# A change to a kernel

A Trainium2 kernel in raw Bass. Each change is traced through the code before it is run; then its result is given, and at the end why.

## The inputs

From the reference program:

~~~python
D_MODEL = 1024
BATCH = 1
SEQ = 256
DEPTH = 2
DEC_BATCH = 8
DEC_SEQ = 4
PAST_LEN = 1024
PAGE_SIZE = 128
N_HEADS = 16
N_KV_HEADS = 4
HEAD_DIM = D_MODEL // N_HEADS
Q_PER_KV = N_HEADS // N_KV_HEADS
IDX_HEADS = 16
IDX_DIM = 64
TOPK_MAX = 256
Q_BLOCK = 128
ATTN_SCALE = HEAD_DIM ** -0.5
INDEX_SCALE = (IDX_HEADS ** -0.5) * (IDX_DIM ** -0.5)
Q_COLS = N_HEADS * HEAD_DIM
KV_COLS = N_KV_HEADS * HEAD_DIM
QI_COLS = IDX_HEADS * IDX_DIM
IN_SPLITS = (Q_COLS, KV_COLS, KV_COLS, QI_COLS, IDX_DIM, IDX_HEADS)
IN_COLS = Q_COLS + 2 * KV_COLS + QI_COLS + IDX_DIM + IDX_HEADS
SSM_GROUP = 16
SSM_GROUPS = D_MODEL // SSM_GROUP
SSM_STATE = 64
DT_MIN = 0.001
DT_MAX = 0.1
D_FF = 2816
N_EXPERTS = 8
TOP_K_EXPERTS = 2
D_FF_EXPERT = 2816
N_ATTN_LAYERS = (DEPTH + 1) // 2
N_SSM_LAYERS = DEPTH // 2
RMS_EPS = 1e-6
kernel_name = "dsa_s5_hybrid_decode_step"
~~~

## The kernel

This version passes the check below. Parts that the changes do not touch are left out, as marked.

~~~python
import math
import numpy as np
import concourse.bass as bass
from concourse import mybir
P = 128
F32, F32R, BF16, I32 = mybir.dt.float32, mybir.dt.float32r, mybir.dt.bfloat16, mybir.dt.int32
ALU, ACT, AX = mybir.AluOpType, mybir.ActivationFunctionType, mybir.AxisListType
D, KD = 1024, 8
TP, NB, TS = 256, 8, 4
NS = NB * TS
T = TP + NS
BLK = [(0, 128), (128, 128), (256, NS)]
NPG, PG = 8, 128
PAST = NPG * PG
NKEY = PAST + NS
POOL = 80
H, G, HD = 16, 4, 64
TOPK_P, TOPK_S = 64, 256
IDX_SCALE = (16 ** -0.5) * (64 ** -0.5)
ATT_SCALE = HD ** -0.5
FF, NF = 2816, 22
NE = 8
SJ = 32
L = 128
EPS = 1e-6
NEG, GONE = -1.0e30, -3.0e38
CAP = 128
ROUNDS = 3
CH, UNIT, RING = 1024, 3072, 6
U_IN, U_WO, U_GU, U_DN, U_S5 = 0, 7, 10, 25, 33
# ... lines 31 to 36 stand in the diff
SLOT_USES = [len(range(s, NF, MSLOTS)) for s in range(MSLOTS)]
Y_BANKS = (0, 1, 2, 3, 4, 7)
def layout(parts):
    at, n = {}, 0
    for name, size in parts:
        at[name] = (n, size)
        n += size
    return at, n
CONST, NCONST = layout([("ident", 128), ("ones", 128), ("pair", 128), ("iota", 128), ("before", 128),
                        ("nc01", 512), ("wsel", 128), ("nmask", 32)])
CONSTB, NCONSTB = layout([("negid", 128), ("rows", 512)])
PARAM, NPARAM = layout([("g0", 8), ("g1", 8), ("g2", 8), ("g3", 8), ("gq", 1), ("dskip", 8), ("gk", 64),
                        ("gki", 64), ("br", 8), ("are", 32), ("aim", 32), ("ldt", 32), ("wr", 64)])
S5P, NS5P = layout([("bre", 512), ("bim", 512), ("s0", 512)])
A_CONST = 0
A_CONSTB = A_CONST + NCONST
A_PARAM = A_CONSTB + NCONSTB // 2
A_X = A_PARAM + NPARAM
A_XN = A_X + KD * T
# ... lines 56 to 62 stand in the diff
B_Q = B_KI + T
B_QB = B_Q + KD * T
B_KT = B_QB + NB * 64
B_KN = B_KT + 2 * T
B_VN = B_KN + 768
B_KIN = B_VN + 768
B_ST = B_KIN + 432
B_KV = B_ST + 128
B_PB = B_KV + 8192
N_PB = 4448
B_SC = B_PB + N_PB
B_SEL = B_SC + NKEY
B_SCP = B_SEL + NKEY // 2
B_SELP = B_SCP + 512
B_END = B_SELP + 256
D_H = A_PH
# ... lines 79 to 85 stand in the diff
S_S5P = S_XS + 2 * SJ * 32
S_END = S_S5P + NS5P
S_U = A_PH
S_AB = S_U + KD * T
S_G = S_AB + 1024
S_GS = S_G + 512
S_PO = S_GS + 512
# ... lines 93 to 95 left out
M_XN = A_PH
M_RT = M_XN + 3 * D
N_RT = 640
M_S = M_RT + N_RT
M_SG = M_S + 3 * CAP
M_ST = M_SG + 3 * CAP
M_SI = M_ST + T
M_H = M_SI + 2 * CAP
# ... lines 104 to 110 stand in the diff
def build(nc, dr):
    up = lambda n: (n + 31) // 32 * 32
    arena_at = up(nc.sbuf_base)
    arena = nc.alloc_sbuf_tensor("arena", [P, A_END], F32)
    ring_at = up(nc.sbuf_base)
# ... lines 116 to 121 stand in the diff
    counts = nc.alloc_sbuf_tensor("counts", [1, 1], I32)
    ps = nc.alloc_psum_tensor("ps", [P, 8, 512], F32)
    def v(off, *dims):
        n = math.prod(dims)
        a = arena[:, off:off + n]
        if len(dims) == 1:
            return a
        names = "abcdef"[:len(dims)]
        return a.rearrange(f"p ({' '.join(names)}) -> p {' '.join(names)}", **dict(zip(names, dims)))
# ... lines 131 to 137 left out
    def const(name):
# ... lines 139 to 146 left out
    ident, ones, pairsum, iota, before = (const(x) for x in ("ident", "ones", "pair", "iota", "before"))
# ... lines 148 to 153 left out
    x, xn, rstd = v(A_X, KD, T), v(A_XN, KD, T), v(A_RS, T)
    qi, qib = v(B_QI, KD, TP), v(B_QIB, NB, 2, 8, TS)
    kit, q, qb = v(B_KI, T), v(B_Q, KD, T), v(B_QB, NB, 2, 2, G, TS)
    kt = v(B_KT, 2, T)
    kn, vn, kin = v(B_KN, 3, 256), v(B_VN, 3, 256), v(B_KIN, 3, 144)
    st = v(B_ST, 128)
    kidx = v(B_KV, NB, PAST)
# ... lines 161 to 165 left out
    sc = v(B_SC, NKEY)
    sel = vb(B_SEL, NKEY)
    scp = v(B_SCP, 2, TP)
    selp = vb(B_SELP, 2, TP)
    hT, sg = v(D_H, NF, T), v(D_SG, 2, T)
    cs = v(D_CS, 2, SJ, L)
    ct = v(S_CT, 3, SJ, 32)
    bt = v(S_BT, 2, KD, 128)
    xs = v(S_XS, 2, SJ, NS)
# ... lines 175 to 179 left out
    xnat = v(M_XN, 3, D)
# ... lines 181 to 185 left out
    xg_hi, xg_lo, ht_hi, ht_lo = (part(x, k) for x, k in (("xg_hi", KD), ("xg_lo", KD), ("ht_hi", 2), ("ht_lo", 2)))
    wg_hi, wd_hi = part("wg_hi", 2), part("wd_hi", 2)
# ... lines 188 to 191 left out
    def sp_(i, n=1):
        return v(A_SP + SJ * i, n * SJ)
    (DT, LR, LI, MAG, KK, RED, SINT, COST, ABR, ABI, DEN, FR, FI, T1, T2, T3, T4, T5) = range(18)
    PWR, CARRY, LASTG, FIN, EPSC = 18, 20, 22, 24, 26
    def ringc(n, part):
        return ring[:, n % RING, part * CH:(part + 1) * CH].rearrange("p (k m) -> p k m", k=KD)
    def past_keys(b):
        if b // 2 in (0, 3):
            return v(B_KV + (b % 2) * 4096, 2, PAST)
        return ring[:, KV_SLOTS[b // 2][2 * (b % 2)], 0:2 * PAST].rearrange("p (a k) -> p a k", a=2)
    def past_values(b, j):
        if b // 2 in (0, 3):
            return v(B_KV + (b % 2) * 4096 + 2048 + j * 256, 256)
        slots = KV_SLOTS[b // 2]
# ... lines 206 to 220 stand in the diff
    def moe_slot_lo(s):
        return ring_lo[:, s, :] if s < RING else more_lo[:, s - RING, :]
    block = nc.Block()
    block.__enter__()
    def page(eng, b, j):
        i = b * NPG + j
        return eng.value_load(pages[0:1, i:i + 1], min_val=0, max_val=POOL - 1)
    def kv_place_free(eng, bp):
        if bp == 0:
            eng.wait_ge(S["idx"], 4)
        elif bp == 1:
# ... lines 232 to 244 stand in the diff
            sp.dma_start(ring[:, n % RING, :], dr["wpre"][n]).then_inc(S[f"ld{n % RING}"], 16)
        for n in range(U_WO):
            load_unit(n)
        for b in range(NB):
            if b % 2 == 0:
                kv_place_free(sp, b // 2)
            for j in range(NPG):
                r = page(sp, b, j)
                sp.dma_start(past_keys(b)[:, :, j * PG:(j + 1) * PG],
                             dr["ck"][bass.ds(r, 1)].rearrange("a p c k -> p (a c) k")
                             ).then_inc(S[f"k_in{b // 2}"], 16)
        sp.wait_ge(S["so_mm"], 3)
        for n in range(U_WO, U_WO + 6):
            load_unit(n)
        sp.wait_ge(S["so_mm"], 4)
        sp.dma_start(v(S_S5P, NS5P), dr["s5p"]).then_inc(S["s5p"], 16)
        for n in range(U_WO + 6, U_PRE):
            if n == U_S5 + 1:
                sp.wait_ge(S["tab"], 1)
                sp.dma_start(v(S_CT, 2, SJ, 32), dr["s5c"]).then_inc(S["s5c"], 16)
# ... lines 265 to 290 left out
        for i, (t0, nt) in enumerate(BLK):
            sp.wait_ge(S["fin_c"], 2 * (i + 1))
            sp.dma_start(dr["y"][t0:t0 + nt, :], v(M_XN, 3, D)[0:nt, i, :]).then_inc(S["out"], 16)
        sp.wait_ge(S["out"], 16 * 3)
        sp.wait_ge(S["act"], 16 * ACT_STORES)
    @block.tensor
    def _(pe):
        mm = nc.tensor.matmul
        def unit_in(n):
            pe.wait_ge(S[f"ld{n % RING}"], 16 * (n // RING + 1))
        def norm_sums(i):
            pe.wait_ge(S["sq"], i + 1)
            for k in range(KD):
                m = mm(ps[:, 7, 0:T], ones, xn[:, k, :], start=(k == 0), stop=(k == KD - 1))
            m.then_inc(S["ss"], 1)
        def project(out, chunk, i=None):
            for k in range(KD):
                if i is not None:
# ... lines 309 to 315 stand in the diff
                unit_in(c // 3)
            if c >= 4:
                pe.wait_ge(S["qi_ev"], c - 3)
            m = project(ps[:, c % 4, 0:T], ringc(c // 3, c % 3), 0 if c == 0 else None)
            m.then_inc(S["qi_mm"], 1)
            if c % 3 == 2:
                pe.wait_ge(S["qi_mm"], c + 1)
                pe.sem_inc(S["unit"], 1)
        for i, (t0, nt) in enumerate(BLK):
# ... lines 325 to 327 left out
            m.then_inc(S["ki_mm"], 1)
        pe.wait_ge(S["ki_mm"], 3)
        pe.sem_inc(S["unit"], 1)
        def q_chunk(c):
            n, part = U_IN + (CQ + c) // 3, (CQ + c) % 3
            unit_in(n)
            if c < 4:
                pe.wait_ge(S["qi_ev"], 4 + c + 1)
# ... lines 336 to 340 left out
                pe.sem_inc(S["unit"], 1)
# ... lines 342 to 345 left out
            nc.tensor.transpose(ps[:, 4, t0:t0 + nt], kin[0:nt, i, 0:128], ident[0:nt, 0:nt]).then_inc(S["ki_tr"], 1)
# ... lines 347 to 367 left out
        for part, (c0, nn) in enumerate(((0, 512), (512, 512), (1024, NS))):
# ... lines 369 to 386 left out
        pe.sem_inc(S["unit"], 2)
        for hf in range(2):
# ... lines 389 to 478 left out
        def s_values(bp):
            pe.wait_ge(S["sl_n"], bp + 1)
            pr = prob[bp % 2]
            for gi, blocks in enumerate(((0, 1, 2, 3), (4, 5, 6, 7), (8,))):
# ... lines 483 to 491 left out
                m.then_inc(S["st_mm"], 1)
            pe.wait_ge(S["st_c"], 3 * bp + 3)
            pe.wait_ge(S[f"v_in{bp}"], 16 * 2 * NPG)
            pt = probt[bp % 2]
            for b2 in range(2):
                for p in range(2):
                    col = 64 * b2 + 32 * p
                    o = ps[:, 3 * (bp % 2) + 2, 128 + col:128 + col + 32]
                    for j in range(9):
                        nk = 128 if j < 8 else NS
                        w = past_values(2 * bp + b2, j)[:, p * 128:(p + 1) * 128] if j < 8 else vn[0:NS, 2, p * 128:(p + 1) * 128]
                        m = mm(o, w, pt[0:nk, j, col:col + 32], start=(j == 0), stop=(j == 8))
            m.then_inc(S["so_mm"], 1)
        for bp in (0, 2):
            s_logits(bp)
            s_logits(bp + 1)
            s_values(bp)
            s_values(bp + 1)
        pe.wait_ge(S["so"], 4)
# ... lines 511 to 520 stand in the diff
        norm_sums(1)
        for f in range(NF):
# ... lines 523 to 532 stand in the diff
                    pe.sem_inc(S["unit"], 1)
        for mch in range(8):
            n = U_DN + mch
            unit_in(n)
            if mch >= 2:
                pe.wait_ge(S["dn"], mch - 1)
            w = ring[:, n % RING, 0:NF * 128].rearrange("p (k m) -> p k m", k=NF)
            for f in range(NF):
                if mch == 0:
                    pe.wait_ge(S["h"], f + 1)
                m = mm(ps[:, 6 + mch % 2, 0:T], w[:, f, :], hT[:, f, :], start=(f == 0), stop=(f == NF - 1))
            m.then_inc(S["dn_mm"], 1)
            pe.wait_ge(S["dn_mm"], mch + 1)
            pe.sem_inc(S["unit"], 1)
# ... lines 547 to 556 stand in the diff
                pe.sem_inc(S["unit"], 1)
        pe.wait_ge(S["bd"], 1)
        for part in range(2):
            if part:
                pe.wait_ge(S["bd"], 2)
            for mch in range(8):
                m = nc.tensor.transpose(ps[:, 2 * part + mch // 4, (mch % 4) * 128:(mch % 4) * 128 + 128],
                                        nbd[:, 4 * mch:4 * mch + 4].rearrange("p a b c -> p (a b c)"), ident)
            m.then_inc(S["bt_mm"], 1)
        pe.wait_ge(S["u"], 8)
        pe.wait_ge(S["bt"], 2)
        pe.wait_ge(S["ctn"], 1)
        def s_in(i):
# ... lines 570 to 572 left out
            if i >= 4:
                pe.wait_ge(S["pin"], i - 3)
            if i >= SJ + 4:
                pe.wait_ge(S["xs"], i - SJ - 3)
# ... lines 577 to 580 left out
        def s_out(i):
# ... lines 582 to 591 left out
            mm(o, ct[:, 1, j, :], pb[:, 0, :], start=False, stop=True).then_inc(S["y_mm"], 1)
# ... lines 593 to 597 left out
        pe.wait_ge(S["hs"], 1)
        for mch in range(8):
            for qd in range(4):
                j = 4 * mch + qd
                o = ps[32 * qd:32 * qd + 32, 6, mch * NS:(mch + 1) * NS]
                mm(o, ct[:, 0, j, :], xs[:, 0, j, :], start=True, stop=False)
                m = mm(o, ct[:, 1, j, :], xs[:, 1, j, :], start=False, stop=True)
        m.then_inc(S["ys_mm"], 1)
        pe.wait_ge(S["z"], 16)
        pe.wait_ge(S["zs"], 1)
        for mch in range(8):
            if mch >= 2:
                pe.wait_ge(S["glu"], mch - 1)
# ... lines 611 to 618 stand in the diff
        norm_sums(3)
        pe.wait_ge(S["xn"], 32)
        for i, (t0, nt) in enumerate(BLK):
            for k in range(KD):
                m = mm(ps[0:nt, 6, i * 8:i * 8 + 8], xn[:, k, t0:t0 + nt], wr[:, k, :], start=(k == 0), stop=(k == KD - 1))
        m.then_inc(S["rl_mm"], 1)
        for i, (t0, nt) in enumerate(BLK):
            for hf in range(2):
                b = 2 * i + hf
                if b == 0:
                    pe.wait_ge(S["glu"], 8)
                for k in range(4):
                    m = nc.tensor.transpose(ps[0:nt, b, k * 128:(k + 1) * 128], xn[:, 4 * hf + k, t0:t0 + nt], ident)
                m.then_inc(S["xt_mm"], 1)
        pe.wait_ge(S["route"], 1)
# ... lines 634 to 640 left out
        m.then_inc(S["pos_mm"], 1)
        def gather(n):
            pe.wait_ge(S["mS"], n + 1)
            for k in range(KD):
# ... lines 645 to 647 left out
                if k % 4 == 3:
                    m.then_inc(S["mg_mm"], 1)
        def expert(n):
            pe.wait_ge(S["xg_lo"], n * 2 + 2)
            def gate_up(j):
                if j == 2:
                    pe.wait_ge(S["macc"], n * 8 + 5)
                if j > 2:
                    pe.wait_ge(S["mh"], n * NF + (j - 2))
# ... lines 657 to 663 stand in the diff
                    mm(o, xg_hi[:, k, :], lo[:, c], start=False, stop=False)
                    m = mm(o, xg_lo[:, k, :], wg_hi[:, j % 2, c], start=False, stop=(k == KD - 1))
                m.then_inc(S["mgu"], 1)
            def turn(j):
                pe.wait_ge(S["mh"], n * NF + (j + 1))
                if j >= 2:
                    pe.wait_ge(S["ht_lo"], n * NF + (j - 1))
                nc.tensor.transpose(ps[:, 5 + j % 2, 0:CAP], he[:, j % 2, :], ident).then_inc(S["ht_mm"], 1)
            def down(j):
                pe.wait_ge(S["ht_lo"], n * NF + (j + 1))
                pe.wait_ge(S["wd_lo"], n * NF + (j + 1))
                if j == 0:
                    pe.wait_ge(S["macc"], n * 8 + 7)
                lo = moe_slot_lo(j % MSLOTS)[:, 2 * CH:3 * CH]
# ... lines 678 to 683 left out
                m.then_inc(S["unit"], 1)
# ... lines 685 to 707 left out
        pe.wait_ge(S["cnt"], 1)
# ... lines 709 to 712 left out
        pe.wait_ge(S["moe_end"], 1)
        for i, (t0, nt) in enumerate(BLK):
            for hf in range(2):
# ... lines 716 to 718 left out
                m.then_inc(S["fin_mm"], 1)
    @block.scalar
    def _(act):
        a = nc.scalar.activation
        cp = nc.scalar.copy
        eps = sp_(EPSC)[:, 0:1]
        def norm(i):
            a(xn.rearrange("p a b -> p (a b)"), x.rearrange("p a b -> p (a b)"), ACT.Square).then_inc(S["sq"], 1)
            act.wait_ge(S["ss"], i + 1)
# ... lines 728 to 735 stand in the diff
        act.wait_ge(S["s5a"], 1)
        a(sp_(MAG), sp_(LR), ACT.Exp).then_inc(S["s5b"], 1)
        act.wait_ge(S["s5a"], 2)
        a(sp_(SINT), sp_(RED), ACT.Sin)
        a(sp_(COST), sp_(T1), ACT.Sin).then_inc(S["s5b"], 1)
        act.wait_ge(S["z_bd"], 1)
        for c in range(8):
            act.wait_ge(S["qi_mm"], c + 1)
            b = ps[:, c % 4, :]
            cp(qi[:, c, :], b[:, 0:TP])
# ... lines 746 to 748 left out
            m.then_inc(S["qi_ev"], 1)
        for i, (t0, nt) in enumerate(BLK):
            act.wait_ge(S["ki_mm"], i + 1)
            if i:
                act.wait_ge(S["ki_ev"], i)
            cp(kin[0:nt, i, 0:64], ps[0:nt, 4 + i, 0:64])
            a(kin[0:nt, i, 128:144], ps[0:nt, 4 + i, 64:80], ACT.Copy, scale=IDX_SCALE)
            a(st[0:nt, 16:80], ps[0:nt, 4 + i, 0:64], ACT.Square, accum_out=st[0:nt, i:i + 1]).then_inc(S["ki_ev"], 1)
# ... lines 757 to 779 left out
        for hf in range(2):
# ... lines 781 to 808 left out
        def p_exp(i):
# ... lines 810 to 817 left out
            for g in range(G):
                m = a(v(B_PB + (i % 2) * 1024, G, 256)[:, g, 0:nk],
                      ps[:, 2 * (i % 2) + g // 2, (g % 2) * 256:(g % 2) * 256 + nk], ACT.Exp,
                      bias=stt[:, 4 + g:5 + g], scale=ATT_SCALE, accum_out=stt[:, 8 + g:9 + g])
# ... lines 822 to 833 left out
        def s_exp(bp):
            act.wait_ge(S["sl_mx"], bp + 1)
            if bp == 0:
                act.wait_ge(S["po_mm"], 8)
            if bp >= 2:
                act.wait_ge(S["st_mm"], 3 * (bp - 1))
            b = ps[:, 3 * (bp % 2):3 * (bp % 2) + 3, :].rearrange("p a b -> p (a b)")
            stt = st[:, 64 + 16 * (bp % 2):80 + 16 * (bp % 2)]
            a(prob[bp % 2], b[:, 0:NKEY], ACT.Exp, bias=stt[:, 1:2], scale=ATT_SCALE, accum_out=stt[:, 2:3]
              ).then_inc(S["sl_e"], 1)
        def s_turn(bp):
            for gi in range(3):
                k = 3 * bp + gi
                act.wait_ge(S["st_mm"], k + 1)
                if gi == 0 and bp >= 2:
                    act.wait_ge(S["so_mm"], bp - 1)
                pt = probt[bp % 2].rearrange("p a b -> p (a b)")
                if gi < 2:
                    cp(pt[:, gi * 512:gi * 512 + 512], ps[:, 6 + k % 2, :]).then_inc(S["st_c"], 1)
                else:
                    cp(pt[0:NS, 1024:1152], ps[0:NS, 6 + k % 2, 0:128]).then_inc(S["st_c"], 1)
        for bp in (0, 2):
            s_exp(bp)
# ... lines 857 to 874 stand in the diff
            cp(bt[:, part].rearrange("p a b -> p (a b)"),
               ps[:, 2 * part:2 * part + 2, :].rearrange("p a b -> p (a b)")).then_inc(S["bt"], 1)
        for i in range(2 * SJ + 8):
            if SJ <= i < 2 * SJ:
                act.wait_ge(S["pin"], i + 1)
                cp(xs[:, :, i - SJ, :], ps[:, i % 4, 0:2 * (L + NS)].rearrange("p (a t) -> p a t", a=2)[:, :, L:L + NS]
                   ).then_inc(S["xs"], 1)
            k = i - 2
            if 0 <= k < 2 * SJ:
                act.wait_ge(S["gs"], k + 1)
                if k == SJ:
                    act.wait_ge(S["carry"], 1)
                gv = v(S_GS + (k % 2) * 256, 2, L)
                cp(v(A_SP + SJ * LASTG, 2, SJ)[:, :, k % SJ], gv[:, :, L - 1]).then_inc(S["last"], 1)
            zi = i // 4 - 2
            if i % 4 == 3 and 0 <= zi < 16:
                act.wait_ge(S["zin"], zi + 1)
                bk, mch = zi // 8, zi % 8
# ... lines 893 to 899 stand in the diff
            a(v(S_G, 2, T)[:, mch % 2, :], ps[:, 2 + mch % 2, 0:T], ACT.Sigmoid).then_inc(S["gsg"], 1)
        act.dma_start(dr["s5p_out"], v(A_SP + SJ * FIN, 2 * SJ)).then_inc(S["act"], 16)
        for part in range(2):
            act.dma_start(dr["s5s_out"][part], v(S_PO, 2, SJ, NB)[:, part]).then_inc(S["act"], 16)
        act.wait_ge(S["glu"], 8)
        norm(3)
        for b in range(6):
            i, hf = b // 2, b % 2
            nt = BLK[i][1]
            act.wait_ge(S["xt_mm"], b + 1)
            m = cp(xnat[0:nt, i, hf * 512:(hf + 1) * 512], ps[0:nt, b, :])
        m.then_inc(S["xnat"], 1)
        act.wait_ge(S["rexp"], 1)
        lg = v(M_RT, 3, 8)
        for i in range(3):
            m = a(v(M_RT + 48, 3, 8)[:, i, :], lg[:, i, :], ACT.Exp, bias=v(M_RT + 72, 3, 8)[:, i, 0:1])
        m.then_inc(S["rexp"], 1)
        def gathered(n):
            for hf in range(2):
                act.wait_ge(S["mg_mm"], n * 2 + (hf + 1))
                cp(xg_hi[:, 4 * hf:4 * hf + 4, :].rearrange("p a b -> p (a b)"), ps[:, 5 + hf, :]
                   ).then_inc(S["xg_hi"], 1)
        def gate_up_high(n, j):
# ... lines 923 to 929 stand in the diff
            for j in range(NF + 1):
                if j < NF:
                    act.wait_ge(S["mgu"], n * NF + (j + 1))
                    if j > 1:
                        act.wait_ge(S["mh"], n * NF + (j - 1))
                    a(sil[:, j % 2, :], ps[:, j % 3, 0:CAP], ACT.Silu).then_inc(S["msil"], 1)
                if j >= 1:
                    act.wait_ge(S["ht_mm"], n * NF + j)
                    if j >= 3:
                        act.wait_ge(S["unit"], n * NF + (U_PRE + j - 2))
                    cp(ht_hi[:, (j - 1) % 2, :], ps[:, 5 + (j - 1) % 2, 0:CAP]).then_inc(S["ht_hi"], 1)
                if j + 2 < NF:
                    gate_up_high(n, j + 2)
                if j < NF:
                    if j >= 2:
                        act.wait_ge(S["unit"], n * NF + (U_PRE + j - 1))
                    cp(wd_hi[:, j % 2, :], moe_slot(j % MSLOTS)[:, 2 * CH:3 * CH]).then_inc(S["wd_hi"], 1)
                if j == 5:
                    act.wait_ge(S["mSt"], n + 1)
                    cp(gatedT, ps[:, 7, 0:T]).then_inc(S["mStc"], 1)
# ... lines 950 to 958 left out
        for b in range(6):
            i, hf = b // 2, b % 2
            nt = BLK[i][1]
            act.wait_ge(S["fin_mm"], b + 1)
            cp(xnat[0:nt, i, hf * 512:(hf + 1) * 512], ps[0:nt, Y_BANKS[b], :]).then_inc(S["fin_c"], 1)
    @block.vector
    def _(dve):
        V = nc.vector
        chained = [0]
        def link(ins):
            chained[0] += 1
            ins.then_inc(S["dve"], 1)
            dve.wait_ge(S["dve"], chained[0])
        V.memset(sp_(EPSC)[:, 0:1], EPS).then_inc(S["bias"], 1)
        link(V.memset(v(B_KN, B_KV - B_KN), 0.0))
        def norm(i):
            dve.wait_ge(S["rt"], i + 1)
            link(V.reciprocal(rstd, rstd))
# ... lines 977 to 983 stand in the diff
        def ts(o, a_, s1, op0, s2=None, op1=None):
            if op1 is None:
                link(V.tensor_scalar(sp_(o), sp_(a_), s1, None, op0))
            else:
                link(V.tensor_scalar(sp_(o), sp_(a_), s1, s2, op0, op1))
        def reduce_angle(o, src):
            big = 1.5 * 2.0 ** 23
            ts(T2, src, 1.0 / (2 * math.pi), ALU.mult, big, ALU.add)
            ts(T2, T2, big, ALU.subtract)
# ... lines 993 to 999 left out
        dve.wait_ge(S["s5b"], 1)
        link(V.tensor_tensor(sp_(LR), param("are"), sp_(DT), ALU.mult))
        V.tensor_tensor(sp_(LI), param("aim"), sp_(DT), ALU.mult).then_inc(S["s5a"], 1)
        dve.wait_ge(S["s5a"], 1)
# ... lines 1004 to 1006 left out
        dve.sem_inc(S["s5a"], 1)
# ... lines 1008 to 1033 left out
        for b2 in range(2):
            for r in range(2):
                dst = st[0:NS, :].rearrange("p (b r c t) -> p b r c t", b=2, r=2, c=8)[:, b2, r]
# ... lines 1037 to 1057 left out
        for hf in range(2):
# ... lines 1059 to 1064 left out
            dve.sem_inc(S["q_n"], 1)
# ... lines 1066 to 1106 left out
            V.tensor_scalar(stt[:, 4:8], stt[:, 0:4], ATT_SCALE, None, ALU.mult).then_inc(S["pl_mx"], 1)
# ... lines 1108 to 1129 left out
        V.tensor_scalar(sel[0:NS, :], sc[0:NS, :], -2.0e38, None, ALU.is_gt).then_inc(S["sel"], 1)
        def s_max(bp):
            stt = st[:, 64 + 16 * (bp % 2):80 + 16 * (bp % 2)]
            b = ps[:, 3 * (bp % 2):3 * (bp % 2) + 3, :].rearrange("p a b -> p (a b)")
            dve.wait_ge(S["sl_mm"], bp + 1)
            link(V.tensor_reduce(stt[:, 0:1], b[:, 0:NKEY], AX.X, ALU.max, negate=True))
            V.tensor_scalar(stt[:, 1:2], stt[:, 0:1], ATT_SCALE, None, ALU.mult).then_inc(S["sl_mx"], 1)
            dve.wait_ge(S["sl_e"], bp + 1)
            link(V.reciprocal(stt[:, 3:4], stt[:, 2:3]))
            V.tensor_scalar(prob[bp % 2], prob[bp % 2], stt[:, 3:4], None, ALU.mult).then_inc(S["sl_n"], 1)
        def s_done(bp):
            dve.wait_ge(S["so_mm"], bp + 1)
            for r in range(2):
                o = slice(64 * r, 64 * r + 64)
                for b2 in range(2):
                    t0 = TP + (2 * bp + b2) * TS
                    src = ps[o, 3 * (bp % 2) + 2, 128 + 64 * b2:192 + 64 * b2].rearrange(
                        "q (p r g t) -> q p r g t", p=2, r=2, g=G)[:, :, r]
                    dst = xn[o, :, t0:t0 + TS].rearrange("q (p g) t -> q p g t", p=2)
                    m = V.tensor_copy(dst, src)
            m.then_inc(S["so"], 1)
        for bp in (0, 2):
            s_max(bp)
# ... lines 1153 to 1187 stand in the diff
        frb = sp_(FR).unsqueeze(2).broadcast_to([P, SJ, 16])
        fib = sp_(FI).unsqueeze(2).broadcast_to([P, SJ, 16])
        for part in range(2):
            V.tensor_tensor(t1, nbim if part else nbre, frb, ALU.mult)
            link(V.tensor_tensor(t2, nbre if part else nbim, fib, ALU.mult))
            if part:
                dve.wait_ge(S["bt_mm"], 1)
            for g2 in range(2):
                o = slice(64 * g2, 64 * g2 + 64)
                link(V.tensor_tensor(nbd[o, :, g2, :], t1[o], t2[o], ALU.add if part else ALU.subtract))
            dve.sem_inc(S["bd"], 1)
        dve.wait_ge(S["s5c"], 16)
        link(V.tensor_scalar(ct[:, 2], ct[:, 0], -1.0, None, ALU.mult))
        V.tensor_scalar(ct[:, 1], ct[:, 1], -1.0, None, ALU.mult).then_inc(S["ctn"], 1)
        link(V.memset(v(A_SP + SJ * CARRY, 2 * SJ), 0.0))
        carry = v(A_SP + SJ * CARRY, 2, SJ)
# ... lines 1204 to 1221 left out
        def sum_in(i):
            ab, gin = v(S_AB + (i % 2) * 512, 2, 2, L), v(S_G + (i % 2) * 256, 2, L)
# ... lines 1224 to 1227 left out
            V.tensor_tensor(gin[:, 1], ab[:, 0, 1], ab[:, 1, 0], ALU.subtract).then_inc(S["gin"], 1)
        def scan(i):
            j = i % SJ
            gin, gs = v(S_G + (i % 2) * 256, 2, L), v(S_GS + (i % 2) * 256, 2, L)
# ... lines 1232 to 1237 left out
            V.tensor_tensor_scan(gs[:, 1], mg, gin[:, 1], carry[:, 1, j:j + 1], ALU.mult, ALU.add).then_inc(S["gs"], 1)
# ... lines 1239 to 1266 left out
        dve.wait_ge(S["gs"], 2 * SJ)
        for t in range(TS):
            hr, hi = (s0[:, 0], s0[:, 1]) if t == 0 else (xv[:, 0, :, :, t - 1], xv[:, 1, :, :, t - 1])
            for part in range(2):
                V.tensor_tensor(ta, hi if part else hr, abr, ALU.mult)
                link(V.tensor_tensor(tb, hr if part else hi, abi, ALU.mult))
                link(V.tensor_tensor(ta, ta, tb, ALU.add if part else ALU.subtract))
                link(V.tensor_tensor(xv[:, part, :, :, t], xv[:, part, :, :, t], ta, ALU.add))
        dve.sem_inc(S["hs"], 1)
        for zi in range(14, 16):
            z_in(zi)
        dve.wait_ge(S["y_mm"], 64)
        dve.wait_ge(S["po_out"], 64)
        link(V.tensor_copy(v(S_PO, 2, SJ, NB), xv[:, :, :, :, TS - 1]))
        dve.wait_ge(S["ys_mm"], 1)
        dve.wait_ge(S["z"], 16)
# ... lines 1283 to 1289 stand in the diff
            V.tensor_tensor(x[:, mch, :], x[:, mch, :], sgm, ALU.add).then_inc(S["glu"], 1)
        norm(3)
        R = lambda k: v(M_RT + 24 * k, 3, 8)
        lg, selm, ex, mx, gt, eq, comb, pos = (R(k) for k in range(8))
        link(V.memset(v(M_RT, N_RT), 0.0))
        dve.wait_ge(S["rl_mm"], 1)
        for i, (t0, nt) in enumerate(BLK):
            link(V.tensor_tensor(lg[0:nt, i, :], ps[0:nt, 6, i * 8:i * 8 + 8], param("br")[0:nt, :], ALU.add))
# ... lines 1298 to 1308 left out
        V.tensor_tensor(selm, gt, eq, ALU.add).then_inc(S["route"], 1)
        dve.wait_ge(S["route"], 1)
        link(V.tensor_scalar(mx, mx, -1.0, None, ALU.mult))
        dve.sem_inc(S["rexp"], 1)
# ... lines 1313 to 1326 left out
        V.tensor_copy(counts[0:1, 0:1], v(M_RT + 216, 1)[0:1, :]).then_inc(S["cnt"], 1)
        dve.wait_ge(S["cnt"], 1)
        dve.wait_ge(S["act"], 16 * ACT_STORES)
        dve.wait_ge(S["xnat"], 1)
        posr, selr, comr = (v(M_RT + o, 80) for o in (240, 320, 400))
        def select(n):
# ... lines 1333 to 1337 left out
                                    comr[0:nt, bass.ds(c, 1)], ALU.is_equal, ALU.mult)
            m.then_inc(S["mS"], 1)
        def gathered(n):
            for hf in range(2):
                dve.wait_ge(S["xg_hi"], n * 2 + (hf + 1))
                k = slice(4 * hf, 4 * hf + 4)
                V.tensor_tensor(xg_lo[:, k, :], ps[:, 5 + hf, :].rearrange("p (a b) -> p a b", a=4), xg_hi[:, k, :],
# ... lines 1345 to 1354 stand in the diff
            for j in range(NF + 1):
                if j < NF:
                    dve.wait_ge(S["msil"], n * NF + (j + 1))
                    if j >= 2:
                        dve.wait_ge(S["ht_mm"], n * NF + (j - 1))
                    V.tensor_tensor(he[:, j % 2, :], sil[:, j % 2, :], ps[:, j % 3, CAP:2 * CAP], ALU.mult
                                    ).then_inc(S["mh"], 1)
                if j >= 1:
                    dve.wait_ge(S["ht_hi"], n * NF + j)
                    if j >= 3:
                        dve.wait_ge(S["unit"], n * NF + (U_PRE + j - 2))
                    V.tensor_tensor(ht_lo[:, (j - 1) % 2, :], ps[:, 5 + (j - 1) % 2, 0:CAP], ht_hi[:, (j - 1) % 2, :],
                                    ALU.subtract).then_inc(S["ht_lo"], 1)
                if j + 2 < NF:
                    gate_up_low(n, j + 2)
                if j == 6:
                    dve.wait_ge(S["mSt"], n + 1)
                    select(n + 1)
            dve.wait_ge(S["unit"], n * NF + (U_PRE + NF))
            V.tensor_copy(yn, ps[:, 3:5, :].rearrange("p a b -> p (a b)")
                          ).then_inc(S["my"], 1)
            gathered(n + 1)
            for k in range(KD):
                dve.wait_ge(S["msc_mm"], n * KD + (k + 1))
                V.tensor_tensor(x[:, k, :], x[:, k, :], ps[:, SCATTER_BANKS[k % 4], 0:T], ALU.add
                                ).then_inc(S["macc"], 1)
        dve.sem_inc(S["macc"], KD)
# ... lines 1382 to 1385 left out
        more = dve.value_load(counts[0:1, 0:1], min_val=0, max_val=T)
        with dve.If(more > CAP):
            with dve.Fori(NE, ROUNDS * NE) as n:
                expert(n)
        V.memset(v(M_RT, 1), 0.0).then_inc(S["moe_end"], 1)
    @block.gpsimd
    def _(pool):
# ... lines 1393 to 1399 stand in the diff
                pool.dma_start(kidx[:, b, j * PG:(j + 1) * PG],
                               dr["cki"][bass.ds(r, 1)].rearrange("a p k -> p (a k)")).then_inc(S["kidx"], 16)
        for b in range(NB):
            if b % 2 == 0:
                kv_place_free(pool, b // 2)
            for j in range(NPG):
# ... lines 1406 to 1411 stand in the diff
            if i >= 2:
                pool.wait_ge(S["y_mm"], i - 1)
            gs = v(S_GS + (i % 2) * 256, 2, L)
            g.tensor_tensor(v(S_PO + (i % 2) * 512, 2, 2, L), gs.unsqueeze(1).broadcast_to([P, 2, 2, L]),
                            cs[:, :, j].unsqueeze(2).broadcast_to([P, 2, 2, L]), ALU.mult).then_inc(S["po_out"], 1)
        def expert(n):
            for j in range(NF):
                pool.wait_ge(S["wd_hi"], n * NF + (j + 1))
                c = slice(2 * CH, 3 * CH)
                g.tensor_tensor(moe_slot_lo(j % MSLOTS)[:, c], moe_slot(j % MSLOTS)[:, c], wd_hi[:, j % 2, :],
                                ALU.subtract).then_inc(S["wd_lo"], 1)
        with pool.Fori(0, NE) as n:
            expert(n)
        pool.wait_ge(S["cnt"], 1)
# ... lines 1426 to 1454 left out
def lay_out(i):
# ... lines 1456 to 1472 left out
    wo = f["attn_w_o"][0][np.concatenate(order)]
# ... lines 1474 to 1480 left out
    for k in range(8):
        dn = wd[:, 128 * k:128 * k + 128].reshape(NF, P, 128).transpose(1, 0, 2).reshape(P, NF * 128)
# ... lines 1483 to 1491 left out
    for src, part in ((mg, 0), (mu, 1)):
# ... lines 1493 to 1522 left out
    sc = np.zeros((2, 2, 64, SJ, 2, 16), np.float32)
# ... lines 1524 to 1531 left out
def kernel(**inputs):
# ... lines 1533 to 1536 left out
    dr = {k: nc.dram_tensor(k, a.shape, mybir.dt.from_np(a.dtype), kind="ExternalInput").ap() for k, a in arrays.items()}
    for k, shape in OUTS.items():
        dr[k] = nc.dram_tensor(k, shape, F32, kind="ExternalOutput").ap()
# ... lines 1540 to 1544 left out
    sp = r["s5p_out"].reshape(2, 64, 2, SJ).transpose(2, 3, 0, 1).reshape(2, 1, 1, 64, 64)
    ss = r["s5s_out"].reshape(2, 2, 64, SJ, NB).transpose(0, 4, 3, 1, 2).reshape(2, 1, NB, 64, 64)
# ... lines 1547 to 1551 left out
~~~

## The check

Each version is built for the chip and then run in the instruction-level simulator with its race detector on. The run must end, and the outputs must be finite and agree with the reference within bounds. A version can fail by a data race, a semaphore race, a deadlock, NaN or inf, wrong values, a read of memory that it has not written, or a refusal by the build. The simulator fills memory that was never written with NaN and refuses most reads of bytes that still belong to an earlier tile.

## Change 1, to the kernel above

~~~diff
--- before.py
+++ after.py
@@ -31,6 +31,7 @@
 U_PRE = 41
 MSLOTS = 8
 KV_SLOTS = {1: (4, 5, 0), 2: (1, 2, 3)}
+C_GU, C_U, C_GL, C_END = 8, 52, 60, 76
 CQI, CKI, CQ, CK, CV = 0, 8, 9, 17, 19
 ACT_STORES = 12
 SCATTER_BANKS = (2, 3, 4, 7)
@@ -56,7 +57,7 @@
 A_RS = A_XN + KD * T
 A_SP = A_RS + T
 N_SP = 40 * SJ
-A_PH = A_SP + N_SP
+A_PH = (A_SP + N_SP + 7) // 8 * 8
 B_QI = A_PH
 B_QIB = B_QI + KD * TP
 B_KI = B_QIB + NB * 64
@@ -79,7 +80,8 @@
 D_SG = D_H + NF * T
 D_CS = D_SG + 2 * T
 D_TMP = D_CS + 2 * SJ * L
-D_END = D_TMP + SJ * L
+D_XH = D_TMP + SJ * L
+D_END = D_XH + KD * T
 S_CT = D_CS + 2 * SJ * L
 S_BT = S_CT + 3 * SJ * 32
 S_XS = S_BT + 2 * KD * 128
@@ -104,7 +106,7 @@
 M_YN = M_H + 2 * CAP
 SPLIT, NSPLIT = layout([("xg_hi", KD * CAP), ("xg_lo", KD * CAP), ("ht_hi", 2 * CAP), ("ht_lo", 2 * CAP),
                         ("wg_hi", 4 * CH), ("wd_hi", 2 * CH)])
-M_SPLIT = M_YN + D
+M_SPLIT = (M_YN + D + 7) // 8 * 8
 M_RING = M_SPLIT + NSPLIT
 M_END = M_RING + (MSLOTS - RING) * UNIT
 A_END = max(B_END, D_END, S_END, M_END)
@@ -116,6 +118,10 @@
     ring = nc.alloc_sbuf_tensor("ring", [P, RING, UNIT], F32)
     split = nc.alloc_sbuf_tensor_at("split", [P, NSPLIT], F32R, offset=arena_at + 4 * M_SPLIT, align_bytes=4)
     ring_lo = nc.alloc_sbuf_tensor_at("ring_lo", [P, RING, UNIT], F32R, offset=ring_at)
+    chunk_hi = nc.alloc_sbuf_tensor("chunk_hi", [P, 2, CH], F32R)
+    xn_lo_at = nc.alloc_sbuf_tensor_at("xn_lo", [P, KD, T], F32R, offset=arena_at + 4 * A_XN, align_bytes=4)
+    xn_hi_at = nc.alloc_sbuf_tensor_at("xn_hi", [P, KD, T], F32R, offset=arena_at + 4 * D_XH, align_bytes=4)
+    z_hi_at = nc.alloc_sbuf_tensor_at("z_hi", [P, KD, T], F32R, offset=arena_at + 4 * S_U, align_bytes=4)
     more_lo = nc.alloc_sbuf_tensor_at("more_lo", [P, MSLOTS - RING, UNIT], F32R, offset=arena_at + 4 * M_RING,
                                       align_bytes=4)
     pages = nc.alloc_sbuf_tensor("pages", [1, NB * NPG], I32)
@@ -206,15 +212,15 @@
         if b % 2 == 0:
             return ring[:, slots[1], j * 256:(j + 1) * 256]
         return ring[:, slots[j // 4], 2048 + (j % 4) * 256:2304 + (j % 4) * 256]
-    names = """const xin pages ld0 ld1 ld2 ld3 ld4 ld5 moe_in0 moe_in1 moe_in2 moe_in3 moe_in4 moe_in5 moe_in6 moe_in7
-        moe_in8 moe_in9 moe_in10 unit sq ss rt xn bias qi_mm qi_ev z_bd ki_mm ki_ev ki_rt kin ki_tr ki_tc
-        kidx idx relu wrep wr_mm wsel sc_mm sc sel q_mm q_ev q_sq q_ss q_rt q_st q_n qb kv_mm kv_ev kv_rt
-        kv_v kn kt_mm kt pi_mm pi_relu pi_acc selp pl_mm pl_mx pl_e pl_n pt_mm pt_c po_mm po k_in0 k_in1
-        k_in2 k_in3 v_in0 v_in1 v_in2 v_in3 sl_mm sl_mx sl_e sl_n st_mm st_c so_mm so wo_mm wo gu_mm gsil h
-        dn_mm dn s5p s5c s5a s5b tab u_mm u bd bt_mm bt ctn xg_hi xg_lo wg_hi wg_lo wd_hi wd_lo ht_mm ht_hi
-        ht_lo bu_mm pin gin gs po_out y_mm zin z last carry xs hs ys_mm zs_in zs gl_mm gsg glu xt_mm xnat
-        rl_mm route pos_mm rexp cnt mS mSt mStc mg_mm mgu msil mh my msc_mm macc moe_end fin_mm fin_c out
-        dve act""".split()
+    names = """const ld0 ld1 ld2 ld3 ld4 ld5 moe_in0 moe_in1 moe_in2 moe_in3 moe_in4 moe_in5 moe_in6 moe_in7 moe_in8
+        moe_in9 moe_in10 unit sq ss rt xn bias qi_mm qi_ev z_bd ki_mm ki_ev ki_rt kin ki_tr ki_tc kidx idx
+        relu wrep wr_mm wsel sc_mm sc sel q_mm q_ev q_sq q_ss q_rt q_st q_n qb kv_mm kv_ev kv_rt kv_v kn
+        kt_mm kt pi_mm pi_relu pi_acc selp pl_mm pl_mx pl_e pl_n pt_mm pt_c po_mm po k_in0 k_in1 k_in2 k_in3
+        v_in0 v_in1 v_in2 v_in3 sl_mm sl_mx sl_e sl_n st_mm st_c so_mm so wo_mm wo gu_mm gsil h dn_mm dn s5p
+        s5c s5a s5b tab u_mm u bd bt_mm bt ctn chunk_hi chunk_lo xn_hi xn_lo rot xg_hi xg_lo wd_hi wd_lo
+        ht_mm ht_hi ht_lo bu_mm pin gin gs po_out y_mm zin z last carry xs hs ys_mm zs_in zs gl_mm gsg glu
+        xt_mm xnat rl_mm route pos_mm rexp cnt mS mSt mStc mg_mm mgu msil mh my msc_mm macc moe_end fin_mm
+        fin_c out dve act""".split()
     S = {n: nc.alloc_semaphore(n) for n in names}
     def moe_slot(s):
         return ring[:, s, :] if s < RING else v(M_RING + (s - RING) * UNIT, UNIT)
@@ -232,13 +238,21 @@
             eng.wait_ge(S["unit"], 7)
         elif bp == 3:
             eng.wait_ge(S["so_mm"], 1)
+    def split_chunk(c):
+        if c < C_GU:
+            return U_WO + c // 3, c % 3, "wo_mm", c + 1
+        if c < C_U:
+            return U_GU + (c - C_GU) // 3, (c - C_GU) % 3, "gu_mm", c - C_GU + 1
+        if c < C_GL:
+            return U_S5 + (c - C_U) // 3, (c - C_U) % 3, "u_mm", c - C_U + 1
+        return U_S5 + (8 + c - C_GL) // 3, (8 + c - C_GL) % 3, "gl_mm", c - C_GL + 1
     @block.sync
     def _(sp):
         sp.dma_start(arena[:, A_PARAM:A_PARAM + NPARAM], dr["params"]).then_inc(S["const"], 16)
         sp.dma_start(arena[:, A_CONST:A_CONST + NCONST], dr["consts"]).then_inc(S["const"], 16)
         sp.dma_start(arena[:, A_CONSTB:A_CONSTB + NCONSTB // 2], dr["constsb"]).then_inc(S["const"], 16)
-        sp.dma_start(arena[:, A_X:A_X + KD * T], dr["xt"]).then_inc(S["xin"], 16)
-        sp.dma_start(pages[0:1, :], dr["page_table"]).then_inc(S["pages"], 16)
+        sp.dma_start(arena[:, A_X:A_X + KD * T], dr["xt"]).then_inc(S["const"], 16)
+        sp.dma_start(pages[0:1, :], dr["page_table"]).then_inc(S["const"], 16)
         def load_unit(n):
             if n >= RING:
                 sp.wait_ge(S["unit"], n - RING + 1)
@@ -309,7 +323,19 @@
                     pe.wait_ge(S["xn"], KD * i + k + 1)
                 m = mm(out, chunk[:, k, :], xn[:, k, :], start=(k == 0), stop=(k == KD - 1))
             return m
-        pe.wait_ge(S["const"], 48)
+        def project_split(out, c, run=None, hi=xn_hi_at):
+            n, part, _, _ = split_chunk(c)
+            pe.wait_ge(S["chunk_lo"], c + 1)
+            lo = ring_lo[:, n % RING, part * CH:(part + 1) * CH]
+            for k in range(KD):
+                if run is not None:
+                    pe.wait_ge(S["xn_lo"], KD * run + k + 1)
+                w = slice(k * 128, (k + 1) * 128)
+                mm(out, chunk_hi[:, c % 2, w], hi[:, k, :], start=(k == 0), stop=False)
+                mm(out, lo[:, w], hi[:, k, :], start=False, stop=False)
+                m = mm(out, chunk_hi[:, c % 2, w], xn_lo_at[:, k, :], start=False, stop=(k == KD - 1))
+            return m
+        pe.wait_ge(S["const"], 80)
         norm_sums(0)
         for c in range(8):
             if c % 3 == 0:
@@ -511,10 +537,9 @@
         pe.wait_ge(S["po"], 8)
         for mch in range(8):
             n, part = U_WO + mch // 3, mch % 3
-            unit_in(n)
             if mch >= 4:
                 pe.wait_ge(S["wo"], mch - 3)
-            project(ps[:, mch % 4, 0:T], ringc(n, part)).then_inc(S["wo_mm"], 1)
+            project_split(ps[:, mch % 4, 0:T], mch, 0 if mch == 0 else None).then_inc(S["wo_mm"], 1)
             if part == 2 or mch == 7:
                 pe.wait_ge(S["wo_mm"], mch + 1)
                 pe.sem_inc(S["unit"], 1)
@@ -523,10 +548,9 @@
             for w in range(2):
                 c = 2 * f + w
                 n, part = U_GU + c // 3, c % 3
-                unit_in(n)
                 if f >= 3:
                     pe.wait_ge(S["h"], f - 2)
-                m = project(ps[:, 3 * w + f % 3, 0:T], ringc(n, part), 1 if c == 0 else None)
+                m = project_split(ps[:, 3 * w + f % 3, 0:T], C_GU + c, 1 if c == 0 else None)
                 m.then_inc(S["gu_mm"], 1)
                 if part == 2 or c == 2 * NF - 1:
                     pe.wait_ge(S["gu_mm"], c + 1)
@@ -547,10 +571,9 @@
         norm_sums(2)
         for mch in range(8):
             n, part = U_S5 + mch // 3, mch % 3
-            unit_in(n)
             if mch >= 2:
                 pe.wait_ge(S["u"], mch - 1)
-            m = project(ps[:, 4 + mch % 2, 0:T], ringc(n, part), 2 if mch == 0 else None)
+            m = project_split(ps[:, 4 + mch % 2, 0:T], C_U + mch, 2 if mch == 0 else None)
             m.then_inc(S["u_mm"], 1)
             if part == 2:
                 pe.wait_ge(S["u_mm"], mch + 1)
@@ -611,8 +634,8 @@
             for w in range(2):
                 c = 8 + 2 * mch + w
                 n, part = U_S5 + c // 3, c % 3
-                unit_in(n)
-                project(ps[:, 2 * w + mch % 2, 0:T], ringc(n, part)).then_inc(S["gl_mm"], 1)
+                project_split(ps[:, 2 * w + mch % 2, 0:T], C_GL + 2 * mch + w, 3 if mch + w == 0 else None, z_hi_at
+                              ).then_inc(S["gl_mm"], 1)
                 if part == 2:
                     pe.wait_ge(S["gl_mm"], 2 * mch + w + 1)
                     pe.sem_inc(S["unit"], 1)
@@ -657,7 +680,7 @@
                 lo = moe_slot_lo(j % MSLOTS)[:, 0:2 * CH]
                 for k in range(KD):
                     if k % 4 == 0:
-                        pe.wait_ge(S["wg_lo"], n * (2 * NF) + (2 * j + k // 4 + 1))
+                        pe.wait_ge(S["chunk_lo"], n * (2 * NF) + (C_END + 2 * j + k // 4 + 1))
                     c = slice(k * 256, (k + 1) * 256)
                     o = ps[:, j % 3, 0:256]
                     mm(o, xg_hi[:, k, :], wg_hi[:, j % 2, c], start=(k == 0), stop=False)
@@ -728,8 +751,17 @@
             if i:
                 act.wait_ge(S["xn"], KD * i)
             a(rstd, ps[:, 7, 0:T], ACT.Sqrt, bias=eps, scale=1.0 / D).then_inc(S["rt"], 1)
-        act.wait_ge(S["xin"], 16)
-        act.wait_ge(S["const"], 48)
+        def chunk_high(c):
+            n, part, _, _ = split_chunk(c)
+            act.wait_ge(S[f"ld{n % RING}"], 16 * (n // RING + 1))
+            if c >= 2:
+                _, _, sem, count = split_chunk(c - 2)
+                act.wait_ge(S[sem], count)
+            cp(chunk_hi[:, c % 2, :], ring[:, n % RING, part * CH:(part + 1) * CH]).then_inc(S["chunk_hi"], 1)
+        def input_high(dst):
+            for k in range(KD):
+                cp(dst[:, k, :], xn[:, k, :]).then_inc(S["xn_hi"], 1)
+        act.wait_ge(S["const"], 80)
         act.wait_ge(S["bias"], 1)
         norm(0)
         a(sp_(DT), param("ldt"), ACT.Exp).then_inc(S["s5b"], 1)
@@ -857,18 +889,35 @@
             s_exp(bp + 1)
             s_turn(bp)
             s_turn(bp + 1)
+        chunk_high(0)
+        chunk_high(1)
+        act.wait_ge(S["so"], 4)
+        act.wait_ge(S["po"], 8)
+        input_high(xn_hi_at)
+        for c in range(2, C_GU + 2):
+            chunk_high(c)
         act.wait_ge(S["wo"], 8)
         act.wait_ge(S["act"], 16 * 9)
         norm(1)
+        act.wait_ge(S["xn"], KD * 2)
+        input_high(xn_hi_at)
         for f in range(NF):
+            for w in range(2):
+                if C_GU + 2 * f + w + 2 < C_U:
+                    chunk_high(C_GU + 2 * f + w + 2)
             act.wait_ge(S["gu_mm"], 2 * f + 1)
             if f >= 2:
                 act.wait_ge(S["h"], f - 1)
             a(sg[:, f % 2, :], ps[:, f % 3, 0:T], ACT.Silu).then_inc(S["gsil"], 1)
+        chunk_high(C_U)
+        chunk_high(C_U + 1)
         act.wait_ge(S["dn"], 8)
         norm(2)
+        act.wait_ge(S["xn"], KD * 3)
+        input_high(xn_hi_at)
         for mch in range(8):
             act.wait_ge(S["u_mm"], mch + 1)
+            chunk_high(C_U + mch + 2)
             cp(u[:, mch, :], ps[:, 4 + mch % 2, 0:T]).then_inc(S["u"], 1)
         for part in range(2):
             act.wait_ge(S["bt_mm"], part + 1)
@@ -893,7 +942,13 @@
                 a(xn[:, mch, bk * L:(bk + 1) * L], v(S_Z, 2, L)[:, zi % 2, :], ACT.Gelu_apprx_tanh).then_inc(S["z"], 1)
         act.wait_ge(S["zs_in"], 1)
         a(xn[:, :, TP:T], v(S_Z, KD, NS), ACT.Gelu_apprx_tanh).then_inc(S["zs"], 1)
+        act.wait_ge(S["z"], 16)
+        act.wait_ge(S["zs"], 1)
+        input_high(z_hi_at)
         for mch in range(8):
+            for c in (C_GL + 2 * mch + 2, C_GL + 2 * mch + 3):
+                if c < C_END:
+                    chunk_high(c)
             act.wait_ge(S["gl_mm"], 2 * mch + 2)
             if mch >= 2:
                 act.wait_ge(S["glu"], mch - 1)
@@ -923,7 +978,7 @@
             act.wait_ge(S[f"moe_in{j % MSLOTS}"], n * (16 * SLOT_USES[j % MSLOTS]) + 16 * (j // MSLOTS + 1))
             for hf in range(2):
                 c = slice(hf * CH, (hf + 1) * CH)
-                cp(wg_hi[:, j % 2, c], moe_slot(j % MSLOTS)[:, c]).then_inc(S["wg_hi"], 1)
+                cp(wg_hi[:, j % 2, c], moe_slot(j % MSLOTS)[:, c]).then_inc(S["chunk_hi"], 1)
         def expert(n):
             gate_up_high(n, 0)
             gate_up_high(n, 1)
@@ -977,7 +1032,17 @@
             for k in range(KD):
                 V.scalar_tensor_tensor(out=xn[:, k, :], in0=x[:, k, :], scalar=gains[i][:, k:k + 1], in1=rstd,
                                        op0=ALU.mult, op1=ALU.mult).then_inc(S["xn"], 1)
-        dve.wait_ge(S["const"], 48)
+        def chunk_low(c):
+            n, part, _, _ = split_chunk(c)
+            w = slice(part * CH, (part + 1) * CH)
+            dve.wait_ge(S["chunk_hi"], c + 1)
+            V.tensor_tensor(ring_lo[:, n % RING, w], ring[:, n % RING, w], chunk_hi[:, c % 2, :], ALU.subtract
+                            ).then_inc(S["chunk_lo"], 1)
+        def input_low(run, hi):
+            for k in range(KD):
+                dve.wait_ge(S["xn_hi"], KD * run + k + 1)
+                V.tensor_tensor(xn_lo_at[:, k, :], xn[:, k, :], hi[:, k, :], ALU.subtract).then_inc(S["xn_lo"], 1)
+        dve.wait_ge(S["const"], 80)
         norm(0)
         def tt(o, a_, b_, op):
             link(V.tensor_tensor(sp_(o), sp_(a_), sp_(b_), op))
@@ -1153,35 +1218,35 @@
             s_max(bp + 1)
             s_done(bp)
             s_done(bp + 1)
+        chunk_low(0)
+        chunk_low(1)
+        input_low(0, xn_hi_at)
         for mch in range(8):
             dve.wait_ge(S["wo_mm"], mch + 1)
+            chunk_low(mch + 2)
             V.tensor_tensor(x[:, mch, :], x[:, mch, :], ps[:, mch % 4, 0:T], ALU.add).then_inc(S["wo"], 1)
         dve.wait_ge(S["act"], 16 * 9)
         norm(1)
+        input_low(1, xn_hi_at)
         def h_chunk(f):
             dve.wait_ge(S["gsil"], f + 1)
             dve.wait_ge(S["gu_mm"], 2 * f + 2)
             V.tensor_tensor(hT[:, f, :], sg[:, f % 2, :], ps[:, 3 + f % 3, 0:T], ALU.mult).then_inc(S["h"], 1)
-        def rotations(w, part):
-            c0, s0_ = cs[:, 0], cs[:, 1]
-            if w == 0:
-                link(V.tensor_copy(cs[:, part, :, 0], sp_(SINT if part else COST)))
-                return
-            t1, t2 = (v(D_TMP + i * SJ * L // 2, SJ * w).rearrange("p (a b) -> p a b", a=SJ) for i in range(2))
-            cw = c0[:, :, w - 1:w].broadcast_to([P, SJ, w])
-            sw = s0_[:, :, w - 1:w].broadcast_to([P, SJ, w])
-            V.tensor_tensor(t1, s0_[:, :, 0:w] if part else c0[:, :, 0:w], cw, ALU.mult)
-            link(V.tensor_tensor(t2, c0[:, :, 0:w] if part else s0_[:, :, 0:w], sw, ALU.mult))
-            link(V.tensor_tensor(cs[:, part, :, w:2 * w], t1, t2, ALU.add if part else ALU.subtract))
         for f in range(NF):
+            for w in range(2):
+                if C_GU + 2 * f + w + 2 < C_U:
+                    chunk_low(C_GU + 2 * f + w + 2)
             h_chunk(f)
-            if 2 <= f < 18:
-                rotations((1 << ((f - 2) // 2)) // 2, f % 2)
-        dve.sem_inc(S["tab"], 1)
         for mch in range(8):
             dve.wait_ge(S["dn_mm"], mch + 1)
             V.tensor_tensor(x[:, mch, :], x[:, mch, :], ps[:, 6 + mch % 2, 0:T], ALU.add).then_inc(S["dn"], 1)
+            if mch == 6:
+                chunk_low(C_U)
+                chunk_low(C_U + 1)
         norm(2)
+        input_low(2, xn_hi_at)
+        for c in range(C_U + 2, C_GL + 2):
+            chunk_low(c)
         dve.wait_ge(S["s5p"], 16)
         link(V.memset(v(S_NB, 1024), 0.0))
         t1, t2 = v(S_AB, SJ, 16), v(S_G, SJ, 16)
@@ -1283,7 +1348,11 @@
         zs = v(S_Z, KD, NS)
         link(V.tensor_tensor(zs, u[:, :, TP:T], param("dskip").unsqueeze(2).broadcast_to([P, KD, NS]), ALU.mult))
         V.tensor_tensor(zs, zs, ps[:, 6, 0:KD * NS].rearrange("p (a b) -> p a b", a=KD), ALU.add).then_inc(S["zs_in"], 1)
+        input_low(3, z_hi_at)
         for mch in range(8):
+            for c in (C_GL + 2 * mch + 2, C_GL + 2 * mch + 3):
+                if c < C_END:
+                    chunk_low(c)
             sgm = v(S_G, 2, T)[:, mch % 2, :]
             dve.wait_ge(S["gsg"], mch + 1)
             link(V.tensor_tensor(sgm, sgm, ps[:, mch % 2, 0:T], ALU.mult))
@@ -1345,10 +1414,10 @@
                                 ALU.subtract).then_inc(S["xg_lo"], 1)
         def gate_up_low(n, j):
             for hf in range(2):
-                dve.wait_ge(S["wg_hi"], n * (2 * NF) + (2 * j + hf + 1))
+                dve.wait_ge(S["chunk_hi"], n * (2 * NF) + (C_END + 2 * j + hf + 1))
                 c = slice(hf * CH, (hf + 1) * CH)
                 V.tensor_tensor(moe_slot_lo(j % MSLOTS)[:, c], moe_slot(j % MSLOTS)[:, c], wg_hi[:, j % 2, c],
-                                ALU.subtract).then_inc(S["wg_lo"], 1)
+                                ALU.subtract).then_inc(S["chunk_lo"], 1)
         def expert(n):
             gate_up_low(n, 0)
             gate_up_low(n, 1)
@@ -1393,7 +1462,7 @@
         g = nc.gpsimd
         g.memset(v(B_QIB, NB * 64), 0.0)
         g.memset(v(B_QB, NB * 64), 0.0).then_inc(S["z_bd"], 1)
-        pool.wait_ge(S["pages"], 16)
+        pool.wait_ge(S["const"], 80)
         for b in range(NB):
             for j in range(NPG):
                 r = page(pool, b, j)
@@ -1406,6 +1475,28 @@
                 r = page(pool, b, j)
                 pool.dma_start(past_values(b, j), dr["cv"][bass.ds(r, 1)].rearrange("a p c -> p (a c)")
                                ).then_inc(S[f"v_in{b // 2}"], 16)
+        turned = [0]
+        def turn_link(ins):
+            turned[0] += 1
+            ins.then_inc(S["rot"], 1)
+            pool.wait_ge(S["rot"], turned[0])
+        def rotations(w, part):
+            c0, s0_ = cs[:, 0], cs[:, 1]
+            if w == 0:
+                turn_link(g.tensor_copy(cs[:, part, :, 0], sp_(SINT if part else COST)))
+                return
+            t1, t2 = (v(D_TMP + i * SJ * L // 2, SJ * w).rearrange("p (a b) -> p a b", a=SJ) for i in range(2))
+            cw = c0[:, :, w - 1:w].broadcast_to([P, SJ, w])
+            sw = s0_[:, :, w - 1:w].broadcast_to([P, SJ, w])
+            g.tensor_tensor(t1, s0_[:, :, 0:w] if part else c0[:, :, 0:w], cw, ALU.mult)
+            turn_link(g.tensor_tensor(t2, c0[:, :, 0:w] if part else s0_[:, :, 0:w], sw, ALU.mult))
+            turn_link(g.tensor_tensor(cs[:, part, :, w:2 * w], t1, t2, ALU.add if part else ALU.subtract))
+        pool.wait_ge(S["s5b"], 3)
+        pool.wait_ge(S["wo"], 1)
+        for w in (0, 1, 2, 4, 8, 16, 32, 64):
+            for part in range(2):
+                rotations(w, part)
+        pool.sem_inc(S["tab"], 1)
         for i in range(2 * SJ):
             j = i % SJ
             pool.wait_ge(S["gs"], i + 1)
~~~

### Trace

1. Hunks in order.
   - Constants: C_GU 8, C_U 52, C_GL 60, C_END 76. A_PH and M_SPLIT rounded up to 8 words; D_XH added after D_TMP.
   - Tensors: `chunk_hi` [P,2,1024] F32R is new. `xn_lo` aliases A_XN, `xn_hi` D_XH, `z_hi` S_U.
   - Semaphores: xin and pages fold into const (target 80); wg_hi/wg_lo become chunk_hi/chunk_lo; xn_hi, xn_lo and rot are added.
   - PE: wo, gate/up, u and glu call `project_split`; their `unit_in` calls go.
   - ACT: `chunk_high`, `input_high`. DVE: `chunk_low`, `input_low`; `rotations` leaves.
   - Pool: `rotations` arrives, writing cs and D_TMP, waiting s5b and wo.

2. Space. Constants: 1312 + 320 + 337 = 1969 words, so A_X=1969, A_XN=4273, A_RS=6577, A_SP=6865, A_PH=8145 rounded to 8152. Relative to A_PH, D_SG=6336, D_CS=6912, D_TMP=15104, D_XH=19200, D_END=21504, S_END=23808, B_END=23328, M_END=21152. A_END is 31960 words, 127840 B. Ring 73728 and chunk_hi 8192 give 209760 B; pages and counts add about 300 B. The Trainium skill gives about 208 KiB usable, 212992 B, so it fits by under 3 KB, short of unseen allocations.

3. Does const at 80 release early? Five DMAs add 16 each, and every printed waiter asks for 80, the full sum. SP reads pages after `kv_place_free`, which at bp 0 waits `idx` 4, after pool's gathers, themselves after const 80. Closed.

4. Are chunk numbers in order on both engines? ACT: 0, 1, then 2..9, then `C_GU + 2 * f + w + 2` giving 10..51, then 52, 53, then 54..61, then 62..75. DVE: 0, 1, 2..9, 10..51, 52 and 53 at dn trip 6, 54..61, 62..75. Each reaches 76, matching C_END in the expert waits.

5. Who orders load, split and matmul? `chunk_high(c)` waits `ld`; `chunk_low` waits `chunk_hi` c+1 and subtracts in place, since `ring_lo` sits at `ring_at`; PE waits `chunk_lo` c+1. The removed `unit_in` is covered transitively. `chunk_high(c)` waits the matmul of c-2, which follows `chunk_low(c-2)`, so both readers of the half are finished. Refill waits `unit`, raised after the matmul's semaphore. Closed.

6. Can the engines lock? Wo: trip 0 of DVE needs wo_mm 1 then chunk 2; `chunk_high(2)` needs wo_mm 1. Chunk 9 is unit 10, loaded after so_mm 3. Gate/up, f=10: PE needs chunks 28, 29, lowered in DVE trip 9; their highs need gu_mm 19 and 20, from f=9. Last: 51 uses gu_mm 42. At dn trip 6, chunks 52 and 53 are unit 33, whose load needs `unit` 28, reached after dn_mm 3. Unit 34 waits `tab` from pool, which depends only on s5b 3 and wo 1. Chunk 61 waits u_mm 8, met in ACT's trip 7. Glu mch 0 needs chunks 60, 61, already lowered. No cycle.

7. Input halves. Run 0: ACT writes `xn_hi` at 19200..21504 after so 4 and po 8; that overlies the end of B_PB and the start of B_SC, whose last printed readers precede. `input_low` waits each xn_hi and PE each xn_lo. Runs 1 and 2 follow wo 8 and dn 8. Run 3 writes `z_hi` over u after z 16 and zs 1; DVE's reads of u for zs precede `zs_in`. `xn_hi` overlaps S_BT and S_XS, but bt is copied after u_mm 8. Values are hi·hi + lo·hi + hi·lo, start and stop once per group. Closed.

8. Legality of the moved rotation: pool uses tensor_copy and tensor_tensor on SBUF only. The Trainium skill warns that consecutive Pool instructions are no barrier between cores; dependent ones use `turn_link`, and the unlinked t1 is followed by a linked t2 in the same queue, each core on its own partitions. Values COST, SINT exist after `wait_ge(S["s5b"], 3)`. DVE's later use of cs is behind `wait_ge(S["s5c"], 16)`, which SP issues after `tab`.

9. Which waits went with the removed DVE block? There, `rotations` ran in the f loop, after
   `dve.wait_ge(S["act"], 16 * 9)` and `norm(1)`. On pool the waits placed right before the block are `pool.wait_ge(S["s5b"], 3)` and `pool.wait_ge(S["wo"], 1)`. What occupies cs earlier? cs is 6912..15104. The attention phase has B_QI 0, B_QIB 2048, B_KI 2560, B_Q 2848, B_QB 5152, B_KT 5664, B_KN 6240, B_VN 7008, B_KIN 7776, B_ST 8208, B_KV 8336. So cs lies over the last 96 words of kn, all of vn, kin and st, and most of the area that starts at B_KV.

10. Engine readers of those: PE reads `vn[0:NS, 2, ...]` in s_values, finished before so 4, hence before wo 1. DMA readers: ACT_STORES is 12 and the printed ACT stores after glu are s5p_out and two s5s_out, three; nine others come earlier, counted by `act`, fitting three blocks of kn, vn and kin. Their issuing lines are left out. Their purpose shows in both engines waiting 16*9 before the dense phase overwrites this region.

11. Is act 144 implied by wo 1? DVE raises wo in its loop `for mch in range(8)`, and its act wait stands after that loop. ACT's act wait follows `act.wait_ge(S["wo"], 8)`. PE prints no act wait before wo_mm. A DMA's reads are known finished through its semaphore: the Trainium skill names the completion semaphore as the ordering available. Thus no printed line joins the nine stores to pool's first writes.

12. First pool write by hand: `cs[:, 0, :, 0]` touches words 6912, 7040, 7168, ... step 128. 6912 is kn offset 672, block 2 column 160; 7040 is vn offset 32, block 0; 7808 is kin offset 32, block 0. Each is in a block that a store would read. Later w fill the gaps.

13. Forecast: space is tight but closes, counters and locks close. The lost act wait leaves pool's cs writes unordered with the cache stores, independent of timing for a detector that follows semaphores. The remaining doubt is an earlier act wait in unprinted lines. A data race is expected.

Verdict before the run: it fails with a data race (chance of passing: 21 in 100).

### Result

The version failed with a data race.

~~~text
RaceCondition: Single-core race (core 0)
WRITE(arena) without proper synchronization with prior op READ(arena) that updates act to 48, but this WRITE only waited on act >= 0. The prior op is SDMA packets on HWDGE queue of Activation (qActDynamicHW) engines 0,1,2,3,4,5,6,7,8,9,10,11,12,13,14,15 (#2 on engine 0).
Prior Instruction I-7920 : ACT DMACopy out=[dt.float32@kiout_set:[[64, 128], [1, 64]]] in=[dt.float32@arena_set+15928:[[31960, 128], [1, 64]]] queue=qActDynamicHW mode=Copy oob_is_err=True cce_op=AluOpType.bypass single_packet=False ant_dge_precooked=True  update:S[act]+=16
Current Instruction I-14234 :  PL TensorCopy wait:S[wo]>=1 out=[dt.float32@arena_set+15064:[[31960, 128], [128, 32]]] in=[dt.float32@arena_set+7089:[[31960, 128], [1, 32]]]  update:S[rot]++1
~~~

## Trying a fix

Steps 9 to 12 found this. The prior read is ACT's `kiout` store from 15928, `A_PH` 8152 plus 7776, bringing `act` to 48. Pool's `TensorCopy` to 15064, `cs` at 6912, waits only `wo` 1; its eighth column, 15960, lies in the stored row. Pool needs `act` 144.

~~~diff
--- before.py
+++ after.py
@@ -1494,4 +1494,5 @@
         pool.wait_ge(S["s5b"], 3)
         pool.wait_ge(S["wo"], 1)
+        pool.wait_ge(S["act"], 16 * 9)
         for w in (0, 1, 2, 4, 8, 16, 32, 64):
             for part in range(2):
~~~

Pool's first `cs` write now follows the full count of the nine early stores, the same 144 that ACT and DVE require. The three later stores come after ACT's own wait for 144, so their increments do not race with this wait. No deadlock appears: the nine stores are likely issued before the dense phase and need neither `rot` nor `tab`. Space and other counts stay unchanged. The main doubt is another fault, hidden so far, in the split halves or in left-out lines. Chance of passing: 78 in 100.

The patched version passed the check.

The run confirms that Pool's wait for 144 orders `cs` after the stores and that no second fault stops the check; the patched version was not run on a chip. The patch cures the fault. It gives up the overlap of Pool's rotations with unfinished stores. It is not the only possible place: Pool could instead wait for a semaphore that ACT or DVE raises after its own wait for 144, such as `rt` at 2. That was not run. The forecast guessed at left-out lines in placing the nine stores before the dense phase.

## Why change 1 failed

The rule is the Trainium skill's, in DMA: Bandwidth & Descriptors: only a DMA's full semaphore increment shows that it has finished. Before the change `rotations` ran on DVE behind `dve.wait_ge(S["act"], 16 * 9)`, which protected these bytes. On Pool, `wo` carries no such completion, since DVE raises it before its own act wait.

A chip has no other ordering either: a late store would write cosines into `kiout`. How likely that timing is was not run.

The trace in hindsight. The forecast before the first run was right, and by the true cause. Steps 9 and 11 decided it, and both hold: the first listed the waits lost with the DVE block, the second showed that `wo` 1 does not imply act 144. Step 12's 7808 is the one word per row that the message's write and read share.

The arena total 31960 of step 2 is the row length in the message, and the build accepted the space.

Step 10 rested on left-out lines for the nine stores; the message confirms a kin read, and the kn and vn stores stay likely. The patched version has the same chunk splitting and semaphores, so the locks and counts of steps 3 to 8 held in the simulator.

To carry over. When a block that overwrites reused memory moves to another engine, list every wait above it on the old queue, DMA completion waits included, and check that the new queue has each one that the moved block's reads and writes need, itself or through a semaphore raised after it.
